# A change to a kernel

A Trainium2 kernel in raw Bass. Each change is traced through the code before it is run; then its result is given, and at the end why.

## The inputs

From the reference program:

~~~python
D_MODEL = 1024
BATCH = 1
SEQ = 256
DEPTH = 2
GRID_W = 64
CTX_LEN = 256
N_MIXERS = 4
Q_BLOCK = 128
ROPE_THETA = 10000.0
NORM_EPS = 1e-6
CONV_WIDTH = 31
CONV_PAD = CONV_WIDTH // 2
GQA_HEADS = 16
GQA_KV_HEADS = 4
GQA_GROUP = GQA_HEADS // GQA_KV_HEADS
GQA_HEAD_DIM = D_MODEL // GQA_HEADS
POOL_WINDOWS = (2, 4, 8, 16)
POOL_GROUP = D_MODEL // len(POOL_WINDOWS)
MLA_HEADS = 16
MLA_NOPE = 64
MLA_ROPE = 32
MLA_V = 64
MLA_QK = MLA_NOPE + MLA_ROPE
MLA_Q_LORA = 768
MLA_KV_LORA = 256
D_FF = 4 * D_MODEL
N_CONV = (DEPTH + 3) // N_MIXERS
N_GQA = (DEPTH + 2) // N_MIXERS
N_POOL = (DEPTH + 1) // N_MIXERS
N_MLA = DEPTH // N_MIXERS
MEM_LEN = 256
EPS = 1e-6
N_NORMS = 8
D_FF_2 = 2816
RW_HEADS = 8
RW_HEAD_DIM = 64
RW_WIDTH = RW_HEADS * RW_HEAD_DIM
RW_DECAY_RANK = 64
RW_AAA_RANK = 64
RW_GATE_RANK = 128
RW_LN_EPS = 64e-5
RW_SIZES = (RW_WIDTH, RW_WIDTH, RW_WIDTH, RW_DECAY_RANK, RW_AAA_RANK, RW_GATE_RANK)
RT_HEADS = 4
RT_KEY_DIM = 128
RT_VAL_DIM = 128
def setup_inputs(seed=0):
    out = dict(first_inputs(seed))
    for name, value in second_inputs(seed + 1).items():
        if name != "x":
            out[name + "_2"] = value
    return out
def setup_inputs(seed=0):
    import zlib
    import numpy as np
    out = dict(_drawn_inputs(seed))
    spreads = {}
    factors = {'conv_b_dw': 3.282,
     'conv_ln_b': 5.32,
     'gqa_q_norm': 8.0,
     'gqa_k_norm': 8.0,
     'rw_ln_g_2': 4.845,
     'rw_ln_b_2': 4.373,
     'rt_gn_g_2': 3.887,
     'rt_gn_b_2': 3.958,
     'dsa_q_norm_g_2': 6.167,
     'dsa_kv_norm_g_2': 8.0,
     'sc_conv_b_2': 48.675}
    for name, (base, spread) in spreads.items():
        noise = np.random.default_rng([zlib.crc32(name.encode()), seed]).standard_normal(out[name].shape)
        drawn = base * np.exp(spread * noise) if base else spread * noise
        out[name] = __import__('jax').numpy.asarray(drawn.astype(out[name].dtype))
    for name, factor in factors.items():
        out[name] = (out[name] * factor).astype(out[name].dtype)
    return out
~~~

## The kernel

This version passes the check below. Parts that the changes do not touch are left out, as marked.

~~~python
from contextlib import ExitStack, contextmanager
import numpy as np
import concourse.bass as bass
from concourse import mybir
F32 = mybir.dt.float32
F32R = mybir.dt.float32r
ACT = mybir.ActivationFunctionType
ALU = mybir.AluOpType
AX = mybir.AxisListType.X
P = 128
T = 256
D = 1024
KT = D // P
RING = 4
HALVES = 3
TURN = 12
FF1_TILES = 4096 // P
FF2_TILES = 2816 // P
M0_PANELS = 30
M1_PANELS = 17
# ... lines 21 to 30 stand in the diff
TOPK = 64
NEG = -1.0e30
TAKEN = -3.0e38
EPS = 1e-6
VECTORS = (
    [("c", 16), ("b_mod", 96), ("norm1", 16), ("norm2", 16), ("dw", TAPS * KT), ("dw_b", KT), ("ln_g", KT),
# ... lines 37 to 45 stand in the diff
        at[name] = (n, width)
        n += width
# ... lines 48 to 53 stand in the diff
    c = {"ident": np.eye(P, dtype=f), "ones": np.ones((P, P), f)}
    c["blk"] = (p[:, None] // 64 == p[None, :] // 64).astype(f)
    def rotation(half):
        m = np.zeros((P, P), f)
        for i in range(P):
            first = i % (2 * half) < half
# ... lines 60 to 90 left out
    c["causal"] = np.concatenate([np.where(s[None, :P] <= p[:, None], 0.0, NEG),
                                  np.where(s[None, :] <= P + p[:, None], 0.0, NEG)], 1)
    c["eps"] = np.tile(np.array([EPS, 64e-5, 0.0, 1.0]), (P, 1))
    return np.ascontiguousarray(np.concatenate([c[n].astype(f) for n, _ in CONSTS], 1))
# ... lines 95 to 120 stand in the diff
    add(k_panels(qkv[:, 1280:1536]), k_panels(qkv[:, :1024]))
    add(k_panels(a["gqa_w_o"][0]))
    mlp(1)
    def ffn(layer, which):
        gate, up = (k_panels(a[n][layer, which]) for n in ("ffn_w_gate_2", "ffn_w_up_2"))
        down = row_panels(a["ffn_w_down_2"][layer, which])
# ... lines 127 to 166 left out
    return np.ascontiguousarray(np.concatenate([v[n] for n, _ in VECTORS], 1))
# ... lines 168 to 171 left out
        self.key, self.eng, self.plan, self.n = key, eng, plan, 0
    def step(self, ins, name=None):
        self.n += 1
        if name is not None:
            self.plan[self.key, name] = self.n
    def base(self, name):
        self.plan[self.key, name] = self.n
    @contextmanager
    def loop(self, turns):
        start = self.n
        with self.eng.Fori(0, turns) as i:
            yield i
        self.n = start + (self.n - start) * turns
def build(nc, const, vec, xs, mem, weights, out, plan):
    with ExitStack() as ctx:
        def sb(name, *shape, dt=F32):
            return ctx.enter_context(nc.sbuf_tensor(name, [P, *shape], dt))
        def sem(name):
            return ctx.enter_context(nc.semaphore(name))
# ... lines 191 to 194 left out
        con = sb("con", CON_N)
        vecs = sb("vecs", VEC_N)
        X = sb("X", KT, 2 * T)
        H = sb("H", KT, 2 * T)
# ... lines 199 to 209 stand in the diff
        full = [sem(f"panel_full{s}") for s in range(RING)]
        natives_done = sem("natives_done")
        lowers_ready = sem("lowers_ready")
        uppers_ready = sem("uppers_ready")
        splits_used = sem("splits_used")
        pe_done, act_done, dve_done, pool_done = (sem(f"{k}_done") for k in ("pe", "act", "dve", "pool"))
        sems = {"pe": pe_done, "act": act_done, "dve": dve_done, "pool": pool_done, "native": natives_done,
                "split": splits_used}
        def at(key, name):
# ... lines 219 to 225 stand in the diff
            return con[:, start:start + width]
        def v(name, i=0, n=1):
            start, _ = VEC_AT[name]
            return vecs[:, start + i:start + i + n]
        def area(at, *shape):
# ... lines 231 to 233 left out
            if len(shape) == 2:
                ap = ap.rearrange("p (a b) -> p a b", a=shape[0])
            if len(shape) == 3:
# ... lines 237 to 250 stand in the diff
        LAT = slice(T, 2 * T)
        ACC = lambda k: ps[:, 4 + k // 2, (k % 2) * T:(k % 2 + 1) * T]
# ... lines 253 to 259 stand in the diff
        GV = area(4096, 4, 2 * P)
        GO = area(5120, KT, T)
# ... lines 262 to 266 left out
        SBI = area(12800, 2, T)
# ... lines 268 to 293 left out
        SU, GB = area(3104, 4, 260), area(4160, 4, T)
        DQ, QI, QL, CKT = area(5184, 4, T), area(6208, 4, T), area(7232, 8, T), area(9280, 2, P)
        RL, SCO, WK, BI, OL = area(9536, 2, T), area(13568, 2, T), area(14080, 2, T), area(14592, 2, T), area(15104, 8, T)
        TOP = small[:, 32:48].rearrange("p (t e) -> p t e", t=2)
        SHH = area(17152, 4, T)
# ... lines 299 to 303 left out
        XA_UNITS = [(h, t, 2) for h in range(4) for t in range(2)]
        DSA_UNITS = [(h, t, t + 1) for h in range(8) for t in range(2)]
# ... lines 306 to 311 stand in the diff
                    native, split = freed(n - RING)
                    if native:
                        sp.wait_ge(natives_done, native)
                    if split:
                        sp.wait_ge(lowers_ready, split)
                sp.dma_start(ring[:, n % RING, :], weights[n]).then_inc(full[n % RING], 16)
            for b in range(4):
                sp.wait_ge(pool_done if b else dve_done, at("pool" if b else "dve", f"f3_x{b}"))
                sp.dma_start(out[:, 2 * b:2 * b + 2, :], X[:, 2 * b:2 * b + 2, LAT]).then_inc(out_stored, 16)
            sp.wait_ge(out_stored, 64)
        @block.tensor
        def _(pe):
            s = Steps("pe", pe, plan)
# ... lines 325 to 331 stand in the diff
                pe.wait_ge(full[slot], value if i is None else 16 * (TURN // RING) * i + value)
                return ring[:, slot, :]
            def used(ins, name=None):
                ins.then_inc(natives_done, 1)
                if name is not None:
                    plan["native", name] = natives[0]
            def turns(n, count):
                panels[0] += (n - 1) * TURN
                count[0] += (n - 1) * TURN
# ... lines 341 to 346 left out
            def column_sums(bank, src, tiles, name, what=ones, wait=None):
                for k in range(tiles):
                    if wait:
                        pe.wait_ge(sems[wait[0]], at(wait[0], wait[1] + f"{k}"))
                    ins = pe.matmul(bank, what, src(k), start=(k == 0), stop=(k == tiles - 1))
                s.step(ins.then_inc(pe_done, 1), name)
# ... lines 353 to 384 left out
            def split_section(tag, size):
                plan["panel", tag], plan["split", tag] = panels[0], splits[0]
                sections.append((panels[0], size))
            def split_tile(dst, name, first=True, halves=lambda half, k: HS2[:, half, k, :]):
                w = split_panel()
                for k in range(KT):
                    ins = three_products(dst, w, slice(k * P, (k + 1) * P), halves(0, k), halves(1, k),
                                         first and k == 0, k == KT - 1)
                ins.then_inc(splits_used, 1)
                plan["split", name] = splits[0]
            def hidden_loop(tag, tiles, kinds):
# ... lines 396 to 434 left out
                for t in range(2 + n * body, tiles):
                    up(t)
                    plan["split", tag + ".last_up"] = splits[0]
# ... lines 438 to 473 stand in the diff
                else:
                    pe.wait_ge(act_done, at("act", "n0rms"))
# ... lines 476 to 507 stand in the diff
                    if u >= 2:
# ... lines 509 to 511 left out
                    s.step(pe.matmul(ps[:, 2 + u % 2, :], blk, SQ[:, u % 2, :], start=True, stop=True).then_inc(pe_done, 1), f"kq_sum{u}")
# ... lines 513 to 966 left out
            plan["panel", "total"] = panels[0]
            plan["split", "sections"] = tuple(sections)
# ... lines 969 to 976 stand in the diff
                for k in range(tiles):
                    if before:
                        before(k)
                    if wait:
                        act.wait_ge(sems[wait[0]], at(wait[0], wait[1].format(k)))
                    s.step(act.activation(dst(k), src(k), ACT.Square).then_inc(act_done, 1), f"{tag}sq{k}")
            def rms(tag, width, n, eps=eps6):
                act.wait_ge(pe_done, at("pe", tag + "sum"))
                s.step(act.activation(RS[:, 0, 0:width], ps[:, 2, 0:width], ACT.Sqrt, bias=eps, scale=1.0 / n).then_inc(act_done, 1),
                       tag + "rms")
            def mod_norm(tag, layer, which, segs, wait, last, shift=True, square=True, before=None):
# ... lines 988 to 993 left out
                for k in range(KT if shift else 0):
                    for g in segs:
                        act.wait_ge(dve_done, at("dve", f"{tag}g{k}_{g}"))
                        m = layer * 48 + 24 * which + k
                        ins = act.activation(H[:, k, g * T:(g + 1) * T], H[:, k, g * T:(g + 1) * T], ACT.Identity,
# ... lines 999 to 1005 stand in the diff
                    used = split - HALVES + 1
                    act.wait_ge(splits_used, used if i is None else used + i * TURN)
                act.copy(WS[:, split % HALVES, 0, :], ring[:, panel % RING, :]).then_inc(uppers_ready, 1)
            def uppers(tag, first, last):
                for n in range(first, last):
                    upper(tag, n)
            def first_uppers(tag):
                for n in range(HALVES):
                    upper(tag, n)
# ... lines 1015 to 1024 left out
            def hidden_act(tag, tiles, kinds, func, nxt=None):
# ... lines 1026 to 1052 left out
                        step_(2 + b, i)
                for t in range(2 + n * body, tiles):
# ... lines 1055 to 1091 stand in the diff
            first_uppers("pw2")
            for k in range(KT):
                act.wait_ge(dve_done, at("dve", f"ln_n{k}"))
                s.step(act.activation(H[:, k, :], CV[:, k, :], ACT.Silu, bias=v("ln_b", k), scale=v("ln_g", k)).then_inc(act_done, 1),
# ... lines 1096 to 1110 stand in the diff
                    act.wait_ge(dve_done, at("dve", f"kq_norm{u - 2}"))
                s.step(act.activation(KQR[:, u % 2, :], ps[:, 2 + u % 2, :], ACT.Sqrt, bias=eps6, scale=1.0 / 64).then_inc(act_done, 1),
# ... lines 1113 to 1338 left out
        def _(dve):
            s = Steps("dve", dve, plan)
            mod = lambda layer, which, k, g: MOD[:, layer * 48 + which * 8 + k, g:g + 1]
            def gain_shift(n, layer, gain, which):
                sc = MOD[:, layer * 48 + which * 8:layer * 48 + which * 8 + 8, :]
                s.step(dve.scalar_tensor_tensor(out=GS[:, n, :, :], in0=sc, scalar=1.0,
                                                in1=gain.unsqueeze(2).to_broadcast([P, KT, 2]),
                                                op0=ALU.add, op1=ALU.mult).then_inc(dve_done, 1))
            def invert(tag, width):
                dve.wait_ge(act_done, at("act", tag + "rms"))
                s.step(dve.reciprocal(RS[:, 0, 0:width], RS[:, 0, 0:width]).then_inc(dve_done, 1), tag + "inv")
                dve.wait_ge(dve_done, s.n)
            def mod_norm(tag, n, segs):
                t0 = min(segs) * T
                invert(tag, len(segs) * T)
                for k in range(KT):
                    for g in segs:
                        s.step(dve.scalar_tensor_tensor(
                            out=H[:, k, g * T:(g + 1) * T], in0=X[:, k, g * T:(g + 1) * T],
# ... lines 1358 to 1364 stand in the diff
            def first_lowers(tag):
                for n in range(HALVES):
                    lower(tag, n)
            def lowers(tag, first, last):
                for n in range(first, last):
                    lower(tag, n)
# ... lines 1371 to 1429 left out
            def gated_add(src, gate, k, g, name):
                s.step(dve.scalar_tensor_tensor(out=X[:, k, g * T:(g + 1) * T], in0=src, scalar=gate,
                                                in1=X[:, k, g * T:(g + 1) * T], op0=ALU.mult, op1=ALU.add).then_inc(dve_done, 1), name)
# ... lines 1433 to 1453 stand in the diff
                dve.wait_ge(act_done, at("act", f"sig{j}"))
# ... lines 1455 to 1479 stand in the diff
            for k in range(KT):
                s.step(dve.tensor_tensor(CV[:, k, :], CV[:, k, :], RS[:, 0, :], ALU.mult).then_inc(dve_done, 1), f"ln_n{k}")
            for k in range(KT):
# ... lines 1483 to 1518 stand in the diff
                    s.step(dve.reciprocal(KQR[:, u % 2, :], KQR[:, u % 2, :]).then_inc(dve_done, 1))
                    dve.wait_ge(dve_done, s.n)
# ... lines 1521 to 1532 left out
            def attention(tag, units, scale, out_src, out_dst, bias=None):
                for u in range(len(units) + 3):
                    if u < len(units):
                        L = units[u][2] * P
# ... lines 1537 to 1885 left out
            for t in range(2):
                L = (t + 1) * P
# ... lines 1888 to 1907 left out
            ffn("f3")
# ... lines 1909 to 1916 stand in the diff
                    cos = c("gqa_cos")[:, half * T:(half + 1) * T] if u < 4 else c("gqa_cos")[:, T:2 * T]
                    q = KQ[:, u, half * T:(half + 1) * T]
                    s.step(pool.tensor_tensor(q, q, cos, ALU.mult).then_inc(pool_done, 1))
# ... lines 1920 to 1970 left out
    plan = {}
    for _ in range(2):
        nc = bacc.Bacc("TRN2", target_bir_lowering=False, num_devices=1)
        ins = [nc.dram_tensor(n, arrays[n].shape, F32, kind="ExternalInput").ap() for n in arrays]
# ... lines 1975 to 1981 left out
    nc, _ = make(bacc, arrays)
    y = run(nc, [arrays], core_ids=[0]).results[0]["y"]
    return np.ascontiguousarray(y.transpose(2, 1, 0)).reshape(1, T, D)
~~~

## The check

Each version is built for the chip and then run in the instruction-level simulator with its race detector on. The run must end, and the outputs must be finite and agree with the reference within bounds. A version can fail by a data race, a semaphore race, a deadlock, NaN or inf, wrong values, a read of memory that it has not written, or a refusal by the build. The simulator fills memory that was never written with NaN and refuses most reads of bytes that still belong to an earlier tile.

## Change 1, to the kernel above

~~~diff
--- before.py
+++ after.py
@@ -21,10 +21,11 @@
 TAPS = 31
 PAD = TAPS // 2
 CHUNK = 512
-CHUNK_TILES = CHUNK // P
-CHUNK_PANELS = KT // 2
-FIRST_CHUNKS = 4
-MOD_CHUNKS = 24
+MOD_GROUPS = 6
+GROUP_PANELS = 2 * KT
+EARLY_TAPS = 10
+CONV_TILES = 8
+DIAGS = 8
 SEG = T + 2 * PAD
 RW_C = 64
 RW_LEVELS = 6
@@ -37,9 +38,10 @@
      ("ln_b", KT), ("gqa_q", 1), ("gqa_k", 1), ("norm_g", 128), ("mem_g", KT), ("rw_mu", 14), ("w0", 4), ("a0", 4),
      ("k_k", 4), ("k_a", 4), ("r_k", 4), ("rw_g", 4), ("rw_b", 4), ("rt_g", 4), ("rt_b", 4), ("dsa_q", 2),
      ("dsa_kv", 1), ("sc_w", 12), ("sc_b", 4)])
-CONSTS = [("ident", 128), ("ones", 128), ("blk", 128), ("gqa_rot", 128), ("rt_rot", 128), ("gqa_cos", 512),
+CONSTS = [("ident", 128), ("ones", 128), ("eps", 4), ("blk", 128), ("gqa_rot", 128), ("rt_rot", 128), ("gqa_cos", 512),
           ("gqa_sin", 512), ("rt_cos", 256), ("rt_sin", 256), ("rt_decay", 1024), ("rw_mask", 512),
-          ("rw_level", 128 * RW_LEVELS), ("causal", 384), ("eps", 4)]
+          ("rw_level", 128 * RW_LEVELS), ("causal", 384)]
+CON_HEAD = 260
 def columns(table):
     at, n = {}, 0
     for name, width in table:
@@ -48,6 +50,19 @@
     return at, n
 VEC_AT, VEC_N = columns(VECTORS)
 CON_AT, CON_N = columns(CONSTS)
+def first_stream():
+    mods, splits = "m" * GROUP_PANELS, "s" * (2 * KT)
+    order = mods + splits[:4]
+    for n in range(GROUP_PANELS):
+        order += "mm" + ("s" if n < 2 * KT - 4 else "")
+    return order + 3 * mods + "s" * KT
+FIRST = first_stream()
+NATIVE_AT = [n for n, kind in enumerate(FIRST) if kind == "m"]
+SPLIT_AT = [n for n, kind in enumerate(FIRST) if kind == "s"]
+MLP0 = []
+for quarter in range(4):
+    MLP0 += [("up", t) for t in range(8 * quarter + (quarter > 0), min(8 * quarter + 9, 32))]
+    MLP0 += [("down", 8 * quarter + j) for j in range(8)]
 def constant_arrays():
     f = np.float32
     p = np.arange(P)
@@ -95,26 +110,27 @@
 def k_panels(w):
     n = w.shape[1] // P
     return w.reshape(KT, P, n, P).transpose(2, 1, 0, 3).reshape(n, P, D)
-def column_panels(w):
-    n = w.shape[1] // CHUNK
-    return w.reshape(KT // 2, 2, P, n, CHUNK).transpose(3, 0, 2, 1, 4).reshape(-1, P, D)
+def group_panels(w):
+    n = w.shape[1] // (4 * CHUNK)
+    return w.reshape(KT, P, n, 2, D).transpose(2, 0, 3, 1, 4).reshape(-1, P, D)
 def row_panels(w):
     return w.reshape(-1, P, D)
 def weight_stream(a):
     out = []
     def add(*panels):
         out.extend(np.asarray(x).reshape(-1, P, D) for x in panels)
-    mod = np.concatenate([column_panels(a["w_mod"][0]), column_panels(a["w_mod"][1])])
-    add(mod[:FIRST_CHUNKS * CHUNK_PANELS])
+    mod = iter(np.concatenate([group_panels(a["w_mod"][0]), group_panels(a["w_mod"][1])]))
     pw1 = k_panels(a["conv_w_pw1"][0])
-    add(np.stack([pw1[:KT], pw1[KT:]], 1))
-    add(mod[FIRST_CHUNKS * CHUNK_PANELS:])
-    add(k_panels(a["conv_w_pw2"][0]))
+    split = iter(np.concatenate([np.stack([pw1[:KT], pw1[KT:]], 1).reshape(-1, P, D), k_panels(a["conv_w_pw2"][0])]))
+    for kind in FIRST:
+        add(next(mod if kind == "m" else split))
+    w_up, w_down = k_panels(a["w_ff1"][0]), a["w_ff2"][0].reshape(4, D, D)
+    w_down = np.concatenate([k_panels(w_down[q]) for q in range(4)])
+    for kind, n in MLP0:
+        add((w_up if kind == "up" else w_down)[n])
     def mlp(layer):
         up, down = k_panels(a["w_ff1"][layer]), row_panels(a["w_ff2"][layer])
         add(up[0:1], np.stack([up[1:], down[:-1]], 1), down[-1:])
-    mlp(0)
-    mlp(0)
     qkv = a["gqa_w_qkv"][0]
     keys = qkv[:, 1024:1280].reshape(D, 4, 1, 64)
     add(k_panels(np.concatenate([keys, keys], 2).reshape(D, 512)))
@@ -199,11 +215,10 @@
         RS = sb("RS", 2, 2 * T)
         MOD = sb("MOD", 96, 2)
         GS = sb("GS", 4, KT, 2)
-        SC = sb("SC", 16)
         small = sb("small", 64)
         ROOTS = small[:, 48:52]
         with ExitStack() as convolution:
-            convolution.enter_context(nc.sbuf_tensor("below", [P, 11264], F32))
+            HID = convolution.enter_context(nc.sbuf_tensor("HID", [P, 11, 2, 2 * T], F32R))
             CH = convolution.enter_context(nc.sbuf_tensor("CH", [P, 2, KT, 2 * T], F32R))
         arena = sb("arena", 22528)
         ps = ctx.enter_context(nc.psum_tensor("ps", [P, 8, 512], F32))
@@ -219,7 +234,7 @@
             return plan.get((key, name), 1)
         def after(key, name):
             return sems[key], at(key, name)
-        inputs_in = [sem(f"{n}_in") for n in ("con", "vec", "x", "mem")]
+        inputs_in = [sem(f"{n}_in") for n in ("con", "vec", "x", "mem", "con_rest")]
         out_stored = sem("out_stored")
         def c(name):
             start, width = CON_AT[name]
@@ -237,14 +252,15 @@
                 ap = ap.rearrange("p (a b c) -> p a b c", a=shape[0], b=shape[1])
             return ap
         def freed(n):
-            split = sum(min(max(n + 1 - start, 0), size) for start, size in plan.get(("split", "sections"), ()))
+            split = FIRST[:n + 1].count("s")
+            split += sum(min(max(n + 1 - start, 0), size) for start, size in plan.get(("split", "sections"), ()))
             return n + 1 - split, split
         def looped(tiles, per):
             return (tiles - 3) // (TURN // per)
         def after_up(t, kinds):
             return kinds - 1 if t == 0 else (kinds + 1) * t + kinds - 2
         TILE_STEPS = {1: (3, 1), 2: (5, 2)}
-        ACC_FREE = {"mlp0c": ("dve", "mlp0c.acc_free"), "mlp0l": ("dve", "mlp0l.acc_free"), "mlp1": ("dve", "mlp1.acc_free"),
+        ACC_FREE = {"mlp1": ("dve", "mlp1.acc_free"),
                     "f0": ("dve", "mlp1_x7"), "f1": ("act", "x0_scaled"), "f2": ("act", "f1_scaled"), "f3": ("act", "x1_scaled")}
         ident, ones, blk = c("ident"), c("ones"), c("blk")
         eps6, eps_rw = c("eps")[:, 0:1], c("eps")[:, 1:2]
@@ -253,7 +269,11 @@
         U = area(0, KT, 2, SEG)
         CV = area(4608, KT, 2 * T)
         SG = area(8704, 2, 2 * T)
-        ROWS = area(9728, 3, CHUNK)
+        ROWS = area(9728, 2, CHUNK)
+        SCP, DIAG = area(19456, KT, 32), area(19712, DIAGS, P)
+        RELU, RELU2 = area(19456, 2, 2 * T), area(20480, 2, 2 * T)
+        MOD_BANK = (6, 5, 6, 0, 6, 0)
+        TILE_BANK = (0, 1, 3, 4)
         HS, HT = area(0, 2, T), area(512, 2, T)
         SGT, SUT = area(1024, 2, T), area(1536, 2, T)
         KQ = area(0, 8, 2 * T)
@@ -306,6 +326,8 @@
         block = ctx.enter_context(nc.Block())
         @block.sync
         def _(sp):
+            sp.dma_start(vecs[:, :], vec).then_inc(inputs_in[1], 16)
+            sp.dma_start(con[:, 0:CON_HEAD], const[:, 0:CON_HEAD]).then_inc(inputs_in[0], 16)
             total = plan.get(("panel", "total"), RING)
             for n in range(total):
                 if n >= RING:
@@ -325,7 +347,7 @@
             panels, natives = [0], [0]
             sections = []
             def panel(i=None, back=0):
-                n = panels[0]
+                n = NATIVE_AT[natives[0]] if natives[0] < len(NATIVE_AT) else panels[0]
                 panels[0] += 1
                 natives[0] += 1
                 slot, value = n % RING, 16 * (n // RING + 1)
@@ -438,36 +460,50 @@
                     down(t - 1)
                 down(tiles - 1)
                 plan["split", tag + ".last"] = splits[0]
-            for q in range(2):
-                pe.wait_ge(inputs_in[q], 16)
-            def mod_rows(n, i=None):
-                for q in range(CHUNK_PANELS):
-                    w = panel(i)
-                    for k in range(2):
-                        c0 = 2 * (2 * q + k)
-                        ins = pe.matmul(ps[0:2, 4 + n % 3, :], SC[:, c0:c0 + 2], w[:, k * CHUNK:(k + 1) * CHUNK],
-                                        start=(q + k == 0), stop=(q == CHUNK_PANELS - 1 and k == 1))
-                    used(ins, f"mod_rows{n}")
-            def mod_turned(n, i=None):
-                copied = at("act", f"mod_row{n}")
-                pe.wait_ge(act_done, copied if i is None else copied + 3 * i)
-                for m in range(CHUNK_TILES):
-                    col = 2 * (CHUNK_TILES * n + m)
-                    dst = ps[:, 7, col:col + 2] if i is None else ps[:, 7, bass.ds(2 * CHUNK_TILES * 3 * i + col, 2)]
-                    ins = pe.matmul(dst, ROWS[0:2, n % 3, m * P:(m + 1) * P], ident[0:2, 0:2], start=True, stop=True)
-                s.step(ins.then_inc(pe_done, 1), f"mod_turned{n}")
+            def mod_panel(g, q):
+                k, right = q // 2, q % 2
+                w = panel()
+                if g and q == 0 and MOD_BANK[g] in MOD_BANK[:g]:
+                    pe.wait_ge(act_done, at("act", f"mod_row{g - 2}"))
+                if (g, q) == (3, 0):
+                    pe.wait_ge(dve_done, at("dve", f"glu{KT - 2}"))
+                for x in range(2):
+                    rows = slice(32 * (2 * right + x), 32 * (2 * right + x) + 32)
+                    ins = pe.matmul(ps[rows, MOD_BANK[g], :], SCP[:, k, :], w[:, x * CHUNK:(x + 1) * CHUNK], start=(k == 0),
+                                    stop=(k == KT - 1), skip_group_check=True)
+                used(ins, f"mod{g}")
+            def mod_turned(g):
+                pe.wait_ge(act_done, at("act", f"mod_row{g}"))
+                pick = ident.rearrange("p (c x) -> p c x", c=4)[:, :, 0:2]
+                for m in range(4):
+                    dst = ps[:, 7, 32 * g + 8 * m:32 * g + 8 * m + 8].rearrange("p (c x) -> p c x", c=4)
+                    ins = pe.matmul(dst, ROWS[:, g % 2, m * P:(m + 1) * P], pick, start=True, stop=True)
+                s.step(ins.then_inc(pe_done, 1), f"mod_turned{g}")
             def norm_sums(tag, t0, width):
                 column_sums(ps[:, 2, 0:width], lambda k: H[:, k, t0:t0 + width], KT, tag + "sum",
                             wait=("act", tag + "sq"))
+            def norm_sum(tag, k, key="act"):
+                pe.wait_ge(sems[key], at(key, f"{tag}sq{k}"))
+                ins = pe.matmul(ps[:, 2, :], ones, H[:, k, :], start=(k == 0), stop=(k == KT - 1), skip_group_check=True)
+                if k == KT - 1:
+                    s.step(ins.then_inc(pe_done, 1), tag + "sum")
+            pe.wait_ge(inputs_in[0], 16)
             pe.wait_ge(act_done, at("act", "silu_c"))
-            mod_rows(0)
-            for n in range(1, FIRST_CHUNKS):
-                mod_rows(n)
-                mod_turned(n - 1)
-            mod_turned(FIRST_CHUNKS - 1)
-            norm_sums("n0", 0, 2 * T)
+            for q in range(12):
+                mod_panel(0, q)
+            for b in range(4):
+                pe.wait_ge(dve_done, at("dve", f"n0_add{b}"))
+                ins = pe.matmul(ps[:, 2, :], ones, H[:, 2 * b, :], start=(b == 0), stop=(b == 3))
+            s.step(ins.then_inc(pe_done, 1), "n0sum")
+            for q in range(12, GROUP_PANELS):
+                mod_panel(0, q)
+            mod_turned(0)
             conv_halves = lambda half, k: CH[:, half, k, :]
-            split_section("pw1", 2 * KT)
+            rest = [(g, q) for g in range(1, MOD_GROUPS) for q in range(GROUP_PANELS)]
+            def mod_panels(first, last):
+                for g, q in rest[first:last]:
+                    mod_panel(g, q)
+            plan["panel", "pw1"], plan["split", "pw1"] = panels[0], splits[0]
             for j in range(KT):
                 if j >= 2:
                     pe.wait_ge(dve_done, at("dve", f"glu{j - 2}"))
@@ -476,32 +512,65 @@
                 if j == 0:
                     first_two((ps[:, 0, :], ps[:, 1, :]), (True, True), "pw1", conv_halves)
                     plan["split", "pw1_0_1"] = splits[0]
+                    mod_panels(0, 4)
                     continue
                 for q in range(2):
                     split_tile(ps[:, 2 * (j % 2) + q, :], f"pw1_{j}_{q}", True, conv_halves)
-            mod_turns = (MOD_CHUNKS - FIRST_CHUNKS) // 3
-            with s.loop(mod_turns) as i:
-                for n in range(FIRST_CHUNKS, FIRST_CHUNKS + 3):
-                    mod_rows(n, i)
-                    if n > FIRST_CHUNKS:
-                        mod_turned(n - 1, i)
-                mod_turned(FIRST_CHUNKS + 2, i)
-            turns(mod_turns, natives)
-            for n in range(FIRST_CHUNKS + 3 * mod_turns, MOD_CHUNKS):
-                mod_rows(n)
-                mod_turned(n)
-            column_sums(ps[:, 0, :], lambda k: CV[:, k, :], KT, "ln_mean", wait=("dve", "conv"))
+                    if (j, q) == (5, 0):
+                        mod_turned(1)
+                    mod_panels(4 * j + 2 * q, 4 * j + 2 * q + 2)
+            taps = [(tap, j) for tap in range(TAPS) for j in range(CONV_TILES, KT)]
+            def diagonal_tap(n):
+                tap, j = taps[n]
+                pe.wait_ge(act_done, at("act", f"diag{n}"))
+                if tap == 0:
+                    pe.wait_ge(dve_done, at("dve", f"glu{j}"))
+                ins = pe.matmul(ps[:, 4 + j - CONV_TILES, :].rearrange("p (g t) -> p g t", g=2), DIAG[:, n % DIAGS, :],
+                                U[:, j, :, tap:tap + T], start=(tap == 0), stop=(tap == TAPS - 1), skip_group_check=True)
+                s.step(ins.then_inc(pe_done, 1), f"tap{n}")
+            for n in range(3 * GROUP_PANELS):
+                mod_panels(32 + n, 33 + n)
+                for i in range(len(taps) * n // 48, len(taps) * (n + 1) // 48):
+                    diagonal_tap(i)
+                if n % GROUP_PANELS == 3:
+                    mod_turned(2 + n // GROUP_PANELS)
+            mod_turned(MOD_GROUPS - 1)
+            order = [*range(CONV_TILES - 2), *range(CONV_TILES, KT), CONV_TILES - 2, CONV_TILES - 1]
+            for n, k in enumerate(order):
+                pe.wait_ge(*after("dve" if k < CONV_TILES else "act", f"conv{k}"))
+                ins = pe.matmul(ps[:, 0, :], ones, CV[:, k, :], start=(n == 0), stop=(n == KT - 1))
+            s.step(ins.then_inc(pe_done, 1), "ln_mean")
             column_sums(ps[:, 2, :], lambda k: H[:, k, :], KT, "ln_var", wait=("act", "ln_sq"))
-            split_section("pw2", KT)
+            plan["panel", "pw2"], plan["split", "pw2"] = panels[0], splits[0]
             first_two((ps[:, 0, :], ps[:, 1, :]), (True, True), "pw2", conv_halves)
             plan["split", "pw2_0"], plan["split", "pw2_1"] = splits[0], splits[0]
             for j in range(2, KT):
                 pe.wait_ge(dve_done, at("dve", f"pw2_{j - 2}"))
                 split_tile(ps[:, j % 2, :], f"pw2_{j}", True, conv_halves)
-            norm_sums("n1", 0, 2 * T)
-            hidden_loop("mlp0c", FF1_TILES, 1)
-            hidden_loop("mlp0l", FF1_TILES, 1)
-            norm_sums("n2", 0, 2 * T)
+                norm_sum("n1", j - 2)
+            norm_sum("n1", KT - 2)
+            norm_sum("n1", KT - 1)
+            split_section("mlp0", len(MLP0))
+            for p, (kind, t) in enumerate(MLP0):
+                dst = ps[:, TILE_BANK[p % 4], :]
+                if p == 1:
+                    first_two((ps[:, 0, :], ps[:, 1, :]), (True, True), "mlp0", conv_halves)
+                if p < 2:
+                    continue
+                if p >= 4:
+                    pe.wait_ge(dve_done, at("dve", f"mlp0_e{p - 4}"))
+                if kind == "up":
+                    split_tile(dst, f"mlp0_{p}", True, conv_halves)
+                    continue
+                first, j = t - t % 8, t % 8
+                if j == 0:
+                    pe.wait_ge(dve_done, at("dve", f"mlp0_h{first + 7}"))
+                split_tile(dst, f"mlp0_{p}", True, lambda half, k: HID[:, (first + k) % 11, half, :])
+                if first == 24 and j >= 2:
+                    norm_sum("n2", j - 2)
+            norm_sum("n2", KT - 2)
+            norm_sum("n2", KT - 1)
+            pe.wait_ge(inputs_in[4], 16)
             def kq_rotated(u):
                 if u < 8:
                     pe.wait_ge(act_done, at("act", f"kq_sq{u}"))
@@ -969,8 +1038,6 @@
         @block.scalar
         def _(act):
             s = Steps("act", act, plan)
-            act.dma_start(con[:, :], const).then_inc(inputs_in[0], 16)
-            act.dma_start(vecs[:, :], vec).then_inc(inputs_in[1], 16)
             act.dma_start(X[:, :, :], xs).then_inc(inputs_in[2], 16)
             def squares(tag, src, dst, tiles, wait=None, before=None):
                 act.activation(small[:, 1:2], eps6, ACT.Sqrt)
@@ -999,7 +1066,8 @@
                                              bias=MOD[:, m, g:g + 1])
                         s.step(ins.then_inc(act_done, 1), f"{tag}h{k}" if g == segs[-1] else None)
             def upper(tag, n, i=None):
-                panel, split = at("panel", tag) + n, at("split", tag) + n
+                split = at("split", tag) + n
+                panel = SPLIT_AT[split] if split < len(SPLIT_AT) else at("panel", tag) + n
                 value = 16 * (panel // RING + 1)
                 act.wait_ge(full[panel % RING], value if i is None else value + i * 16 * (TURN // RING))
                 if i is not None or split >= HALVES:
@@ -1055,37 +1123,55 @@
                     step_(t)
                 if nxt:
                     uppers(nxt, 0, 2)
-            def mod_rows(n, i=None):
-                done = at("native", f"mod_rows{n}")
-                act.wait_ge(natives_done, done if i is None else done + TURN * i)
-                s.step(act.copy(ROWS[0:2, n % 3, :], ps[0:2, 4 + n % 3, :]).then_inc(act_done, 1), f"mod_row{n}")
+            def mod_row(g):
+                act.wait_ge(natives_done, at("native", f"mod{g}"))
+                if g >= 2:
+                    act.wait_ge(pe_done, at("pe", f"mod_turned{g - 2}"))
+                s.step(act.copy(ROWS[:, g % 2, :], ps[:, MOD_BANK[g], :]).then_inc(act_done, 1), f"mod_row{g}")
             act.wait_ge(inputs_in[1], 16)
-            s.step(act.activation(SC[:, :], v("c", 0, 16), ACT.Silu).then_inc(act_done, 1), "silu_c")
+            act.wait_ge(pool_done, at("pool", "silu_pad"))
+            s.step(act.activation(SCP[:, :, 0:2], v("c", 0, 16).rearrange("p (k g) -> p k g", g=2), ACT.Silu).then_inc(act_done, 1), "silu_c")
             act.wait_ge(inputs_in[0], 16)
             act.wait_ge(inputs_in[2], 16)
             squares("n0", lambda k: X[:, k, :], lambda k: H[:, k, :], KT)
-            for n in range(FIRST_CHUNKS):
-                mod_rows(n)
-            first_uppers("pw1")
-            mod_norm("n0", 0, 0, (0, 1), None, None, shift=False, square=False)
+            rms("n0", 2 * T, D)
+            mod_row(0)
+            uppers("pw1", 0, 2)
+            act.wait_ge(dve_done, at("dve", "n0_gain"))
             for k in range(KT):
+                act.wait_ge(dve_done, at("dve", f"n0_x{k}"))
                 for g in range(2):
-                    act.wait_ge(dve_done, at("dve", f"n0g{k}_{g}"))
-                    s.step(act.activation(CH[:, 0, k, g * T:(g + 1) * T], H[:, k, g * T:(g + 1) * T], ACT.Identity,
-                                          bias=MOD[:, k, g:g + 1]).then_inc(act_done, 1), f"pw1_u{k}_{g}")
-                plan["act", f"pw1_u{k}"] = s.n
+                    part = slice(g * T, (g + 1) * T)
+                    s.step(act.activation(CH[:, 0, k, part], H[:, k, part], ACT.Identity, bias=MOD[:, k, g:g + 1],
+                                          scale=GS[:, 0, k, g:g + 1]).then_inc(act_done, 1), f"pw1_u{k}")
+            upper("pw1", 2)
+            act.dma_start(con[:, CON_HEAD:CON_N], const[:, CON_HEAD:CON_N]).then_inc(inputs_in[4], 16)
             for j in range(KT):
                 uppers("pw1", 2 * j + 3, min(2 * j + 5, 2 * KT))
                 act.wait_ge(splits_used, at("split", f"pw1_{j}_1"))
                 if j >= 2:
                     act.wait_ge(dve_done, at("dve", f"glu{j - 2}"))
                 s.step(act.activation(SG[:, j % 2, :], ps[:, 2 * (j % 2) + 1, :], ACT.Sigmoid).then_inc(act_done, 1), f"sig{j}")
-            mod_turns = (MOD_CHUNKS - FIRST_CHUNKS) // 3
-            with s.loop(mod_turns) as i:
-                for n in range(FIRST_CHUNKS, FIRST_CHUNKS + 3):
-                    mod_rows(n, i)
-            for n in range(FIRST_CHUNKS + 3 * mod_turns, MOD_CHUNKS):
-                mod_rows(n)
+                if j == 4:
+                    mod_row(1)
+            taps = [(tap, j) for tap in range(TAPS) for j in range(CONV_TILES, KT)]
+            def diagonals(first, last):
+                for n in range(first, last):
+                    tap, j = taps[n]
+                    if n >= DIAGS:
+                        act.wait_ge(pe_done, at("pe", f"tap{n - DIAGS}"))
+                    s.step(act.activation(DIAG[:, n % DIAGS, :], ident, ACT.Identity, scale=v("dw", tap * KT + j)).then_inc(act_done, 1),
+                           f"diag{n}")
+            built = 0
+            for g in range(2, MOD_GROUPS):
+                lead = min(len(taps) * GROUP_PANELS * (g - 2) // 48 + 6, len(taps))
+                diagonals(built, lead)
+                built = lead
+                mod_row(g)
+            diagonals(built, len(taps))
+            for j in range(CONV_TILES, KT):
+                act.wait_ge(pe_done, at("pe", f"tap{len(taps) - 1}"))
+                s.step(act.activation(CV[:, j, :], ps[:, 4 + j - CONV_TILES, :], ACT.Identity, bias=v("dw_b", j)).then_inc(act_done, 1), f"conv{j}")
             squares("ln_", lambda k: CV[:, k, :], lambda k: H[:, k, :], KT, ("dve", "ln_c{}"))
             act.wait_ge(pe_done, at("pe", "ln_var"))
             s.step(act.activation(RS[:, 0, :], ps[:, 2, :], ACT.Sqrt, bias=eps6, scale=1.0 / D).then_inc(act_done, 1), "ln_rms")
@@ -1096,15 +1182,37 @@
                        f"ln_h{k}")
                 act.wait_ge(act_done, s.n)
                 s.step(act.copy(CH[:, 0, k, :], H[:, k, :]).then_inc(act_done, 1), f"pw2_u{k}")
-            next_upper = lambda k: upper("pw2", k + HALVES) if k + HALVES < KT else upper("mlp0c", k + HALVES - KT)
-            mod_norm("n1", 0, 1, (0, 1), ("dve", "pw2_{}"), None, shift=False, before=next_upper)
+            act.activation(small[:, 1:2], eps6, ACT.Sqrt)
+            for k in range(KT):
+                act.wait_ge(dve_done, at("dve", f"pw2_{k}"))
+                s.step(act.activation(H[:, k, :], X[:, k, :], ACT.Square).then_inc(act_done, 1), f"n1sq{k}")
+                if k + HALVES < KT:
+                    upper("pw2", k + HALVES)
+                else:
+                    upper("mlp0", k + HALVES - KT)
+            rms("n1", 2 * T, D)
             mlp_shift = lambda layer, g: (lambda k: MOD[:, layer * 48 + 24 + k, g:g + 1])
-            input_uppers("mlp0c", lambda k: H[:, k, 0:T], "n1g{}_0", None, mlp_shift(0, 0))
-            hidden_act("mlp0c", FF1_TILES, 1, ACT.Relu)
-            input_uppers("mlp0l", lambda k: H[:, k, LAT], "n1g{}_1", "mlp0c.last_up", mlp_shift(0, 1))
-            first_uppers("mlp0l")
-            hidden_act("mlp0l", FF1_TILES, 1, ACT.Relu)
-            mod_norm("n2", 1, 0, (0, 1), ("dve", "mlp0l_x{}"), ("split", "mlp0l.last"))
+            for k in range(KT):
+                for g in range(2):
+                    part = slice(g * T, (g + 1) * T)
+                    act.wait_ge(dve_done, at("dve", f"n1g{k}_{g}"))
+                    s.step(act.activation(CH[:, 0, k, part], H[:, k, part], ACT.Identity, bias=mlp_shift(0, g)(k)).then_inc(act_done, 1),
+                           f"mlp0_u{k}")
+            def last_square(k):
+                act.wait_ge(dve_done, at("dve", f"mlp0_x{k}"))
+                s.step(act.activation(H[:, k, :], X[:, k, :], ACT.Square).then_inc(act_done, 1), f"n2sq{k}")
+            for p, (kind, t) in enumerate(MLP0):
+                if kind == "up":
+                    act.wait_ge(splits_used, at("split", "mlp0") + max(p + 1, 2))
+                    if t >= 2:
+                        act.wait_ge(dve_done, at("dve", f"mlp0_r{t - 2}"))
+                    s.step(act.activation(RELU[:, t % 2, :], ps[:, TILE_BANK[p % 4], :], ACT.Relu).then_inc(act_done, 1), f"mlp0_r{t}")
+                if p + HALVES < len(MLP0):
+                    upper("mlp0", p + HALVES)
+                if kind == "down" and t > 24:
+                    last_square(t - 25)
+            last_square(KT - 1)
+            mod_norm("n2", 1, 0, (0, 1), None, None, square=False)
             def kq_rms(u):
                 act.wait_ge(pe_done, at("pe", f"kq_sum{u}"))
                 if u >= 2:
@@ -1358,7 +1466,8 @@
                             scalar=GS[:, n, k, g:g + 1], in1=RS[:, 0, g * T - t0:(g + 1) * T - t0],
                             op0=ALU.mult, op1=ALU.mult).then_inc(dve_done, 1), f"{tag}g{k}_{g}")
             def lower(tag, n, i=None):
-                panel, split = at("panel", tag) + n, at("split", tag) + n
+                split = at("split", tag) + n
+                panel = SPLIT_AT[split] if split < len(SPLIT_AT) else at("panel", tag) + n
                 dve.wait_ge(uppers_ready, split + 1 if i is None else split + 1 + i * TURN)
                 dve.tensor_tensor(WS[:, split % HALVES, 1, :], ring[:, panel % RING, :],
                                   WS[:, split % HALVES, 0, :].bitcast(F32), ALU.subtract).then_inc(lowers_ready, 1)
@@ -1433,21 +1542,49 @@
             dve.wait_ge(inputs_in[1], 16)
             for n, which in enumerate((1, 7, 9, 15)):
                 s.step(dve.tensor_scalar(HG[:, n, :], v("norm_g", which * 8, 8), 0.5, None, ALU.mult).then_inc(dve_done, 1), "half_gains")
-            dve.wait_ge(pe_done, at("pe", f"mod_turned{FIRST_CHUNKS - 1}"))
-            s.step(dve.tensor_tensor(MOD[:, 0:16, :], ps[:, 7, 0:32].rearrange("p (m g) -> p m g", g=2),
-                                     v("b_mod", 0, 16).unsqueeze(2).to_broadcast([P, 16, 2]), ALU.add).then_inc(dve_done, 1), "mod_first")
+            def mod_add(g):
+                dve.wait_ge(pe_done, at("pe", f"mod_turned{g}"))
+                turned = ps[:, 7, 32 * g:32 * g + 32].rearrange("p (m c x) -> p c m x", m=4, c=4)
+                bias = v("b_mod", 16 * g, 16).rearrange("p (c m) -> p c m", c=4).unsqueeze(3).to_broadcast([P, 4, 4, 2])
+                s.step(dve.tensor_tensor(MOD[:, 16 * g:16 * g + 16, :].rearrange("p (c m) x -> p c m x", c=4), turned, bias,
+                                         ALU.add).then_inc(dve_done, 1))
+            for b in range(4):
+                dve.wait_ge(act_done, at("act", f"n0sq{2 * b + 1}"))
+                s.step(dve.tensor_tensor(H[:, 2 * b, :], H[:, 2 * b, :], H[:, 2 * b + 1, :], ALU.add).then_inc(dve_done, 1), f"n0_add{b}")
+            invert("n0", 2 * T)
+            for k in range(KT):
+                s.step(dve.tensor_tensor(H[:, k, :], X[:, k, :], RS[:, 0, :], ALU.mult).then_inc(dve_done, 1), f"n0_x{k}")
+            mod_add(0)
             dve.wait_ge(dve_done, s.n)
             gain_shift(0, 0, v("norm1", 0, 8), 1)
-            dve.wait_ge(inputs_in[2], 16)
-            first_lowers("pw1")
-            mod_norm("n0", 0, (0, 1))
+            plan["dve", "n0_gain"] = s.n
+            lowers("pw1", 0, 2)
+            dve.wait_ge(dve_done, at("dve", "n0_gain"))
             for k in range(KT):
                 for g in range(2):
                     part = slice(g * T, (g + 1) * T)
-                    dve.wait_ge(act_done, at("act", f"pw1_u{k}_{g}"))
-                    s.step(dve.scalar_tensor_tensor(out=CH[:, 1, k, part], in0=H[:, k, part], scalar=mod(0, 0, k, g),
-                                                    in1=CH[:, 0, k, part].bitcast(F32), op0=ALU.add,
-                                                    op1=ALU.subtract).then_inc(dve_done, 1), f"pw1_l{k}")
+                    s.step(dve.tensor_scalar(CV[:, k, part], H[:, k, part], GS[:, 0, k, g:g + 1], mod(0, 0, k, g), ALU.mult,
+                                             ALU.add).then_inc(dve_done, 1))
+                dve.wait_ge(act_done, at("act", f"pw1_u{k}"))
+                dve.wait_ge(dve_done, s.n)
+                s.step(dve.tensor_tensor(CH[:, 1, k, :], CV[:, k, :], CH[:, 0, k, :].bitcast(F32), ALU.subtract).then_inc(dve_done, 1),
+                       f"pw1_l{k}")
+            lower("pw1", 2)
+            cv = lambda j: CV[:, j, :].rearrange("p (g t) -> p g t", g=2)
+            taps = [(tap, j) for j0 in range(0, CONV_TILES, 2) for tap in range(TAPS) for j in (j0, j0 + 1)]
+            def convolve(first, last):
+                for tap, j in taps[first:last]:
+                    src = U[:, j, :, tap:tap + T]
+                    w = v("dw", tap * KT + j)
+                    if tap == 0:
+                        dve.wait_ge(dve_done, at("dve", f"glu{j}"))
+                        ins = dve.tensor_scalar(cv(j), src, w, v("dw_b", j), ALU.mult, ALU.add)
+                    else:
+                        dve.wait_ge(dve_done, at("dve", f"tap{tap - 1}_{j}"))
+                        ins = dve.scalar_tensor_tensor(out=cv(j), in0=src, scalar=w, in1=cv(j), op0=ALU.mult, op1=ALU.add)
+                    s.step(ins.then_inc(dve_done, 1), f"tap{tap}_{j}")
+                    if tap == TAPS - 1:
+                        plan["dve", f"conv{j}"] = s.n
             dve.wait_ge(pool_done, at("pool", "pad"))
             for j in range(KT):
                 lowers("pw1", 2 * j + 3, min(2 * j + 5, 2 * KT))
@@ -1455,25 +1592,23 @@
                 s.step(dve.tensor_tensor(U[:, j, :, PAD:PAD + T],
                                          ps[:, 2 * (j % 2), :].rearrange("p (g t) -> p g t", g=2),
                                          SG[:, j % 2, :].rearrange("p (g t) -> p g t", g=2), ALU.mult).then_inc(dve_done, 1), f"glu{j}")
-            cv = lambda j: CV[:, j, :].rearrange("p (g t) -> p g t", g=2)
-            for j0 in range(0, KT, 2):
-                for tap in range(TAPS):
-                    for j in (j0, j0 + 1):
-                        src = U[:, j, :, tap:tap + T]
-                        w = v("dw", tap * KT + j)
-                        dve.wait_ge(dve_done, s.n - 1)
-                        if tap == 0:
-                            ins = dve.tensor_scalar(cv(j), src, w, v("dw_b", j), ALU.mult, ALU.add)
-                        else:
-                            ins = dve.scalar_tensor_tensor(out=cv(j), in0=src, scalar=w, in1=cv(j),
-                                                           op0=ALU.mult, op1=ALU.add)
-                        s.step(ins.then_inc(dve_done, 1), f"conv{j}" if tap == TAPS - 1 else None)
+                if j >= 2:
+                    convolve(EARLY_TAPS * (j - 2), EARLY_TAPS * (j - 1))
+            convolve(EARLY_TAPS * (KT - 2), len(taps))
             dve.wait_ge(pe_done, at("pe", "ln_mean"))
             s.step(dve.tensor_scalar(RS[:, 1, :], ps[:, 0, :], 1.0 / D, None, ALU.mult).then_inc(dve_done, 1))
             dve.wait_ge(dve_done, s.n)
+            for k in range(CONV_TILES, KT):
+                dve.wait_ge(act_done, at("act", f"conv{k}"))
             for k in range(KT):
                 s.step(dve.tensor_tensor(CV[:, k, :], CV[:, k, :], RS[:, 1, :], ALU.subtract).then_inc(dve_done, 1), f"ln_c{k}")
             first_lowers("pw2")
+            for g in range(1, MOD_GROUPS):
+                mod_add(g)
+            dve.wait_ge(dve_done, s.n)
+            gain_shift(1, 0, v("norm2", 0, 8), 4)
+            gain_shift(2, 1, v("norm1", 8, 8), 1)
+            gain_shift(3, 1, v("norm2", 8, 8), 4)
             dve.wait_ge(act_done, at("act", "ln_rms"))
             s.step(dve.reciprocal(RS[:, 0, :], RS[:, 0, :]).then_inc(dve_done, 1))
             dve.wait_ge(dve_done, s.n)
@@ -1483,36 +1618,43 @@
                 dve.wait_ge(act_done, at("act", f"pw2_u{k}"))
                 s.step(dve.tensor_tensor(CH[:, 1, k, :], H[:, k, :], CH[:, 0, k, :].bitcast(F32),
                                          ALU.subtract).then_inc(dve_done, 1), f"pw2_l{k}")
-            dve.wait_ge(pe_done, at("pe", f"mod_turned{MOD_CHUNKS - 1}"))
-            s.step(dve.tensor_tensor(MOD[:, 16:96, :], ps[:, 7, 32:192].rearrange("p (m g) -> p m g", g=2),
-                                     v("b_mod", 16, 80).unsqueeze(2).to_broadcast([P, 80, 2]), ALU.add).then_inc(dve_done, 1), "mod_rest")
-            dve.wait_ge(dve_done, s.n)
-            gain_shift(1, 0, v("norm2", 0, 8), 4)
-            gain_shift(2, 1, v("norm1", 8, 8), 1)
-            gain_shift(3, 1, v("norm2", 8, 8), 4)
             for j in range(KT):
                 if j + HALVES < KT:
                     lower("pw2", j + HALVES)
                 else:
-                    lower("mlp0c", j + HALVES - KT)
+                    lower("mlp0", j + HALVES - KT)
                 dve.wait_ge(splits_used, at("split", f"pw2_{j}"))
                 gated_add(ps[:, j % 2, 0:T], mod(0, 2, j, 0), j, 0, None)
                 gated_add(ps[:, j % 2, T:2 * T], mod(0, 2, j, 1), j, 1, f"pw2_{j}")
             mod_norm("n1", 1, (0, 1))
-            s.base("mlp0c.acc_free")
-            input_lowers("mlp0c", lambda k: H[:, k, 0:T], lambda k: mod(0, 3, k, 0))
-            hidden_dve("mlp0c", FF1_TILES, 1)
-            input_lowers("mlp0l", lambda k: H[:, k, LAT], lambda k: mod(0, 3, k, 1))
-            first_lowers("mlp0l")
-            dve.wait_ge(splits_used, at("split", "mlp0c.last"))
             for k in range(KT):
-                gated_add(ACC(k), mod(0, 5, k, 0), k, 0, f"mlp0c_x{k}")
-            s.base("mlp0l.acc_free")
-            hidden_dve("mlp0l", FF1_TILES, 1)
-            dve.wait_ge(splits_used, at("split", "mlp0l.last"))
-            for k in range(KT):
-                gated_add(ACC(k), mod(0, 5, k, 1), k, 1, f"mlp0l_x{k}")
+                dve.wait_ge(act_done, at("act", f"mlp0_u{k}"))
+                for g in range(2):
+                    part = slice(g * T, (g + 1) * T)
+                    s.step(dve.scalar_tensor_tensor(out=CH[:, 1, k, part], in0=H[:, k, part], scalar=mod(0, 3, k, g),
+                                                    in1=CH[:, 0, k, part].bitcast(F32), op0=ALU.add,
+                                                    op1=ALU.subtract).then_inc(dve_done, 1), f"mlp0_l{k}")
+            for p, (kind, t) in enumerate(MLP0):
+                got = ps[:, TILE_BANK[p % 4], :]
+                if kind == "up":
+                    slot = t % 11
+                    dve.wait_ge(act_done, at("act", f"mlp0_r{t}"))
+                    s.step(dve.tensor_tensor(RELU2[:, t % 2, :], RELU[:, t % 2, :], got, ALU.mult).then_inc(dve_done, 1), f"mlp0_r{t}")
+                    plan["dve", f"mlp0_e{p}"] = s.n
+                    dve.wait_ge(dve_done, s.n)
+                    s.step(dve.tensor_copy(HID[:, slot, 0, :], RELU2[:, t % 2, :]).then_inc(dve_done, 1))
+                    dve.wait_ge(dve_done, s.n)
+                    s.step(dve.tensor_tensor(HID[:, slot, 1, :], RELU2[:, t % 2, :], HID[:, slot, 0, :].bitcast(F32),
+                                             ALU.subtract).then_inc(dve_done, 1), f"mlp0_h{t}")
+                else:
+                    dve.wait_ge(splits_used, at("split", "mlp0") + p + 1)
+                    for g in range(2):
+                        gated_add(got[:, g * T:(g + 1) * T], mod(0, 5, t % 8, g), t % 8, g, f"mlp0_x{t % 8}" if t >= 24 else None)
+                    plan["dve", f"mlp0_e{p}"] = s.n
+                if p + HALVES < len(MLP0):
+                    lower("mlp0", p + HALVES)
             mod_norm("n2", 2, (0, 1))
+            dve.wait_ge(inputs_in[4], 16)
             for u in range(10):
                 if u < 8:
                     dve.wait_ge(act_done, at("act", f"kq_rms{u}"))
@@ -1909,8 +2051,9 @@
         @block.gpsimd
         def _(pool):
             s = Steps("pool", pool, plan)
+            s.step(pool.memset(SCP, 0.0).then_inc(pool_done, 1), "silu_pad")
             s.step(pool.memset(U[:, :, :, :], 0.0).then_inc(pool_done, 1), "pad")
-            pool.wait_ge(inputs_in[0], 16)
+            pool.wait_ge(inputs_in[4], 16)
             for u in range(8):
                 pool.wait_ge(pe_done, at("pe", f"kq_rot{u}"))
                 for half in range(2):
~~~

### Trace

1. The diff, hunk by hunk.
- Constants: MOD_GROUPS 6, GROUP_PANELS 16, EARLY_TAPS 10, CONV_TILES 8, DIAGS 8. `con` is reordered, with CON_HEAD 260.
- FIRST, NATIVE_AT, SPLIT_AT and MLP0 give the panel order. `weight_stream` is regrouped.
- `below` becomes HID [P,11,2,512]. SC is dropped. SCP, DIAG, RELU and RELU2 enter the arena, and ROWS has 2 slots.
- `inputs_in` gains `con_rest`. `freed` counts splits through FIRST.
- sync: vecs and the head of con are loaded first.
- PE: `mod_panel`, `mod_turned`, `norm_sum`, an interleaved pw1, and the MLP0 loop on banks 0, 1, 3, 4.
- ACT: `mod_row`, the n0 path, diagonals, the n1 loop, and the MLP0 loop.
- DVE: `mod_add`, the n0 path, `convolve`, and the MLP0 loop. Pool: a memset of SCP, and a wait on `inputs_in[4]`.

2. Stream counts. FIRST has 16 m, 4 s, 16 pairs "mm" with 12 s, 48 m and 8 s: 96 natives, 24 splits, 120 panels. pw1 uses splits 0..15 and pw2 uses 16..23. The mlp0 section starts at panel 120, split 24, with len(MLP0) = 9+8+8+7 ups and 32 downs = 64. `split < len(SPLIT_AT)` hands over exactly at 24. The counts agree.

3. Space. HID takes 11·2·512 = 11264 columns, the old size, and CH takes 8192, together 19456. The arena lies over both. SCP is 19456..19711, DIAG 19712..20735, RELU 19456..20479 and RELU2 20480..21503, under 22528. RELU replaces SCP only after PE has finished every mod panel, since its ACT write waits on later `splits_used`. The layout holds.

4. Modulation. Group g writes rows 32·(2·right+x), one quadrant each, K = 128, M = 32. PSUM's zero region is bank × quadrant on trn2 (the Trainium skill, PSUM page), so the four interleaved groups keep separate bits. `pick` selects columns 32c and 32c+1, and `mod_add` maps (m c x) to 16g+4c+m, which matches `group_panels`. SCP columns 2..31 are zero from `silu_pad`, and ACT waits for it. Reuse of bank 6 by g=2 waits for `mod_row0`, by g=4 for `mod_row2`; bank 0 by g=3 waits for `glu6`, by g=5 for `mod_row3`. ROWS reuse waits for `mod_turned{g-2}`. Bank 7 is read by `mod_add(0)` before `glu3`, which PE awaits before `mod_turned(1)`; the other reads follow `ln_mean`. No conflict is found.

5. n0 path. PE reads H[2b] after `n0_add{b}`. DVE overwrites H only after `invert`, behind `n0rms` and `n0sum`. X is covered because the ACT squares waited for `inputs_in[2]` and DVE waits for those squares. GS and MOD are covered by `n0_gain`. DVE's temporary in CV is replaced by tap 0, which waits for `glu{j}`, a later count. Clean.

6. Does the pw1 interleave starve the ring? After split 2j PE wants rest 4j at panel 20+6j, whose slot needs `freed(16+6j)`: lowers through split 2j+2. ACT's upper for it needs splits_used 2j, already reached. After split 2j+1 the needed lower is 2j+3, whose upper needs 2j+1 splits used. At j=7 the mod pieces reach 32, so groups 1 and 2 are finished. `mod_turned(1)` at j=5 waits for `mod_row(1)`, issued after sig4, and sig4 needs pw1_4_1 and `glu2`. This progresses.

7. Convolution. CONV_TILES = KT = 8 makes the PE and ACT tap lists empty, so DIAG is unused and `lead` is 0. On DVE there are 8·31 = 248 taps. j=2 runs taps 0..9 of tiles 0 and 1, and j=7 runs 50..59, still in the first pair. Each waits for its own predecessor, and `conv{k}` is named at tap 30. PE's order list covers 0..7. Fine.

8. Up to pw2. DVE finishes `ln_c`, then `first_lowers("pw2")`. ACT's `first_uppers("pw2")` follows `ln_rms`, which needs only `ln_c` through `ln_sq` and `ln_var`, so those lowers proceed. `uppers_ready` is then 16 + 3 = 19. ACT does the `ln_h` and `pw2_u` loop, which holds no `upper`. PE runs `first_two` on splits 16 and 17.

9. The pw2 and n1 loops. Question: who produces the fourth upper of pw2, and before what wait?
DVE at j=0: `lower("pw2", j + HALVES)` comes first. It is lower("pw2", 3), split 19, so `dve.wait_ge(uppers_ready, split + 1)` asks for 20. Only afterwards does DVE wait for `splits_used` and run the two `gated_add`s, the second named `pw2_0`.
ACT at k=0: `act.wait_ge(dve_done, at("dve", f"pw2_{k}"))` comes first, then the Square, then `upper("pw2", k + HALVES)`, which would raise `uppers_ready` to 20.
So ACT waits for `pw2_0`, which lies behind DVE's wait for 20, and the increment to 20 lies behind ACT's wait.

10. Can another increment of `uppers_ready` break this? Only `upper` is shown making it. The printed calls before this point are pw1's 0, 1, 2 and 3..15, and the three of `first_uppers("pw2")`: 19 in all. Calls for mlp0 come later in ACT's own stream. In the removed code, `before=next_upper` was passed to `squares`, which calls `before(k)` ahead of the wait, so upper 3 preceded the wait for `pw2_0`. The new loop inverts that order while the DVE loop keeps `lower` first. `pw2_0` is a real step number above what DVE has reached, so the wait cannot pass early.

11. The remaining places, briefly. In MLP0, HID slot t%11: up 11 refills slot 0 and is computed after down 7 in PE order; downs 8..15 read slots 8, 9, 10, 0..4 while up 16 fills slot 5. Bank reuse waits for `mlp0_e{p-4}`. Both ACT and DVE put upper and lower p+3 after their work on tile p, and DVE's work on p waits on an up tile for ACT's `mlp0_r`, issued before that upper, and on a down tile for PE's `splits_used`, so no cycle arises there. The body of `first_two` is left out and is not judged.

12. Weighing. The cycle of step 9 holds on every schedule: DVE stops for `uppers_ready` 20, ACT stops for `pw2_0`, and PE then stops for `pw2_0` at j=2. No earlier race, illegal operand or unwritten read was found in the printed lines. The forecast is a hang in the first pw2 iteration.

Verdict before the run: it deadlocks (chance of passing: 3 in 100).

### Result

The version deadlocked.

~~~text
DeadlockException: Deadlock detected!
simulate(): machine quiescent with 20 timeline(s) still parked — deadlock:
  core 0 I-12790: parked on SemWait { wait: SyncWait { sync_type: semaphore, id: 110, ant_name: Some("dve_done"), wait_mode: sem_ge_imm, wait_value: Some(335), wait_reg: None }, receive_overhead_ns: 8 }
  core 0 I-15813: parked on SemWait { wait: SyncWait { sync_type: semaphore, id: 106, ant_name: Some("uppers_ready"), wait_mode: sem_ge_imm, wait_value: Some(20), wait_reg: None }, receive_overhead_ns: 7 }
  core 0 I-19130: parked on SemWait { wait: SyncWait { sync_type: semaphore, id: 108, ant_name: Some("pe_done"), wait_mode: sem_ge_imm, wait_value: Some(15), wait_reg: None }, receive_overhead_ns: 35 }
[cut]
~~~

## Trying a fix

Step 9 found it. The count 335 on dve_done is `pw2_0`, awaited by ACT; `uppers_ready` 20 is DVE's wait in `lower("pw2", 3)`. The pe_done 15 wait lies downstream, likely in Pool. The repair restores upper before the `pw2_{k}` wait.

~~~diff
--- before.py
+++ after.py
@@ -1185,10 +1185,10 @@
             act.activation(small[:, 1:2], eps6, ACT.Sqrt)
             for k in range(KT):
-                act.wait_ge(dve_done, at("dve", f"pw2_{k}"))
-                s.step(act.activation(H[:, k, :], X[:, k, :], ACT.Square).then_inc(act_done, 1), f"n1sq{k}")
                 if k + HALVES < KT:
                     upper("pw2", k + HALVES)
                 else:
                     upper("mlp0", k + HALVES - KT)
+                act.wait_ge(dve_done, at("dve", f"pw2_{k}"))
+                s.step(act.activation(H[:, k, :], X[:, k, :], ACT.Square).then_inc(act_done, 1), f"n1sq{k}")
             rms("n1", 2 * T, D)
             mlp_shift = lambda layer, g: (lambda k: MOD[:, layer * 48 + 24 + k, g:g + 1])
~~~

Upper 3 needs `splits_used` 17, which the first pair supplies, so DVE gets 20 and reaches `pw2_0`. Each later upper needs only split k used, and its own WS and ring waits still guard it. Step counts and space are unchanged. The risk is a fault hidden in the MLP0 loop, which has not yet run, or in the unprinted body of `first_two`; the HID slots and bank waits recount cleanly. Chance of passing: 77 in 100.

The patched version passed the check.

The run confirms that the stream reaches its end with upper ahead of the `pw2_{k}` wait, MLP0 loop included; the patched version was not run on a chip. The patch cures the cycle, adds no wait and gives up no part of the change. The try placed `pe_done` 15 in Pool, a guess that rests on left-out lines and that the pass does not settle. The printed lines show no other place to mend.

## Why change 1 failed

The deciding rule comes from the code: an instruction behind a blocked wait in its own stream cannot supply what that wait needs. Before the change, the removed call passed `before=next_upper` to `mod_norm`, and `squares` calls `before(k)` ahead of its wait; the hand-over between them is left out. By these same waits a chip would hang too (not run); the Trainium skill's page on debugging hangs lists an unsatisfiable set of semaphore waits as a usual cause.

The trace in hindsight. The forecast was right. Steps 9 and 10 decided it, and their waits and counts hold.

Step 6 is false at the ends: rest 4j "needs `freed(16+6j)`: lowers through split 2j+2" gives split 2 at j=0, but `freed(16)` counts one split, so lower 0 is enough. At j=7 it gives 16, and the companion "2j+3" gives 17, but only splits 0..15 precede those panels. The panel number "20+6j" also fails at j=7: the last four pairs carry no split, so rest 28 is panel 60, not 62. No cycle follows there.

Step 5's "DVE overwrites H only after `invert`" is false as written: `n0_add{b}` writes H[2b] in place before it. PE reads H[2b] only after that step, so no fault follows. Step 10's "was passed to `squares`" is inexact: the removed line passes `next_upper` to `mod_norm`.

Step 7's "j=2 runs taps 0..9 of tiles 0 and 1" is false: those are list entries 0..9, tap numbers 0..4 of each tile.

Step 8 rests partly on `first_two`, whose body is left out. The pass of the patched version settles that the rest of the stream runs to the end in the simulator.

To carry over. When a callback that ran before a wait is inlined into a loop, check that its semaphore increment still precedes the wait, and follow the peer engine's loop for one trip with real counts to see whether it needs that increment first.
